# A change to a kernel

A Trainium2 kernel in Tile for eight cores. Each change is traced through the code before it is run; then its result is given, and at the end why.

## The inputs

From the reference program:

~~~python
D_MODEL = 1024
BATCH = 1
SEQ = 512
DEPTH = 2
GRID_W = 64
CTX_LEN = 256
HEAD_DIM = 64
NORM_EPS = 1e-6
POOL_WIDTH = D_MODEL // 4
POOL_WINDOWS = (2, 4, 8, 16)
POOL_GROUP = POOL_WIDTH // 4
GLA_WIDTH = D_MODEL // 4
GLA_DK = 64
GLA_DV = 64
GLA_HEADS = GLA_WIDTH // GLA_DV
GLA_GATE_RANK = 16
GLA_GATE_NORM = 16.0
GLA_CHUNK = 64
ATTN_WIDTH = D_MODEL // 2
ATTN_Q_HEADS = ATTN_WIDTH // HEAD_DIM
ATTN_KV_HEADS = ATTN_Q_HEADS // 4
ATTN_KV_WIDTH = ATTN_KV_HEADS * HEAD_DIM
Q_BLOCK = 128
ROPE_THETA = 10000.0
MLP_HIDDEN = 4 * D_MODEL
IN_SIZES = (POOL_WIDTH,
            GLA_HEADS * GLA_DK, GLA_HEADS * GLA_DK,
            GLA_WIDTH, GLA_WIDTH,
            GLA_GATE_RANK, GLA_GATE_RANK,
            ATTN_WIDTH, ATTN_KV_WIDTH, ATTN_KV_WIDTH)
IN_WIDTH = sum(IN_SIZES)
MIX_WIDTH = POOL_WIDTH + GLA_WIDTH + ATTN_WIDTH
kernel_name = "hybrid_pool_gla_gqa_prefix_dit"
_drawn_inputs = setup_float32
def setup_float32(seed: int = 0) -> dict:
    key = jax.random.key(0)
    ks = jax.random.split(key, 20)
    D = D_MODEL
    nrm = lambda k, shape, scale: jax.random.normal(k, shape, jnp.float32) * scale
    return {
        "x": nrm(ks[0], (BATCH, SEQ, D), 1.0),
        "c": nrm(ks[1], (BATCH, D), 1.0),
        "ctx": nrm(ks[2], (BATCH, CTX_LEN, D), 1.0),
        "c_ctx": nrm(ks[3], (D,), 1.0),
        "w_mod": nrm(ks[4], (DEPTH, D, 6 * D), 0.5 * D ** -0.5),
        "b_mod": nrm(ks[5], (DEPTH, 6 * D), 0.01),
        "g_mix": 1.0 + nrm(ks[6], (DEPTH, D), 0.05),
        "w_in": nrm(ks[7], (DEPTH, D, IN_WIDTH), D ** -0.5),
        "w_pool": nrm(ks[8], (DEPTH, 4, POOL_GROUP, POOL_GROUP), POOL_GROUP ** -0.5),
        "s_pool": 1.0 + nrm(ks[9], (DEPTH, POOL_WIDTH), 0.1),
        "w_gate": nrm(ks[10], (DEPTH, 2, GLA_GATE_RANK, GLA_HEADS * GLA_DK), GLA_GATE_RANK ** -0.5),
        "b_gate": nrm(ks[11], (DEPTH, 2, GLA_HEADS * GLA_DK), 0.1),
        "g_gla": 1.0 + nrm(ks[12], (DEPTH, GLA_DV), 0.05),
        "g_q": 1.0 + nrm(ks[13], (DEPTH, HEAD_DIM), 0.05),
        "g_k": 1.0 + nrm(ks[14], (DEPTH, HEAD_DIM), 0.05),
        "w_out": nrm(ks[15], (DEPTH, MIX_WIDTH, D), MIX_WIDTH ** -0.5),
        "g_mlp": 1.0 + nrm(ks[16], (DEPTH, D), 0.05),
        "w_up": nrm(ks[17], (DEPTH, D, MLP_HIDDEN), D ** -0.5),
        "w_down": nrm(ks[18], (DEPTH, MLP_HIDDEN, D), MLP_HIDDEN ** -0.5),
        "g_final": 1.0 + nrm(ks[19], (D,), 0.05),
    }
def setup_float32(seed=0):
    import zlib
    import numpy as np
    out = dict(_drawn_inputs(seed))
    spreads = {}
    factors = {'ctx': 2.845,
     'g_mix': 3.336,
     's_pool': 3.017,
     'b_gate': 8.0,
     'g_gla': 8.0,
     'g_q': 8.0,
     'g_k': 8.0,
     'g_mlp': 3.409}
    for name, (base, spread) in spreads.items():
        noise = np.random.default_rng([zlib.crc32(name.encode()), seed]).standard_normal(out[name].shape)
        drawn = base * np.exp(spread * noise) if base else spread * noise
        out[name] = __import__('jax').numpy.asarray(drawn.astype(out[name].dtype))
    for name, factor in factors.items():
        out[name] = (out[name] * factor).astype(out[name].dtype)
    return out
def setup_inputs():
    return {k: jnp.asarray(v).astype(jnp.bfloat16) for k, v in setup_float32(0).items()}
~~~

## The kernel

This version passes the check below.

~~~python
import math
import numpy as np
from concourse import mybir
import concourse.bass as bass
RG = [list(range(8))]
F32, F16, BF16 = mybir.dt.float32, mybir.dt.float16, mybir.dt.bfloat16
U16 = mybir.dt.uint16
ACTF = mybir.ActivationFunctionType
ALU = mybir.AluOpType
AX = mybir.AxisListType
CORES = ("core_a", "core_b", "hbm")
SC = 16.0
EPS = 1e-6
def input_shard_spec():
    return {
        "x": (None, None, CORES),
        "ctx": (None, None, CORES),
        "b_mod": (None, None),
        "g_mix": (None, CORES),
        "g_mlp": (None, CORES),
        "g_final": (CORES,),
        "s_pool": (None, CORES),
        "w_up": (None, None, CORES),
        "w_down": (None, CORES, None),
        "w_out": (None, None, CORES),
    }
def _tables():
    t = np.arange(512)
    rows, cols = t // 64, t % 64
    inv = 10000.0 ** (-np.arange(0, 32, 2) / 32.0)
    ar, ac = rows[:, None] * inv, cols[:, None] * inv
    perm = np.concatenate([np.arange(16, 32), np.arange(0, 16), np.arange(48, 64), np.arange(32, 48)])
    cos = np.concatenate([np.cos(ar), np.cos(ar), np.cos(ac), np.cos(ac)], 1).T
    sin = np.concatenate([-np.sin(ar), np.sin(ar), -np.sin(ac), np.sin(ac)], 1).T
    sin = sin[perm]
    cossin = np.stack([np.concatenate([cos, cos], 0), np.concatenate([sin, sin], 0)], 1)
    rot = np.zeros((128, 128), np.float32)
    for h in (0, 64):
        rot[h + perm, h + np.arange(64)] = 1.0
    ident = np.eye(128, dtype=np.float32)
    band = np.zeros((4, 128, 5, 128), np.float32)
    for g, w in enumerate((2, 4, 8, 16)):
        n = 384
        tt = np.arange(n)
        lo = np.clip(tt - w // 2, 0, n - 1)
        hi = np.clip(tt + w // 2 - 1, 0, n - 1)
        m = ((tt[None] >= lo[:, None]) & (tt[None] <= hi[:, None])) / (hi - lo + 1)[:, None] - np.eye(n)
        b = lambda s, o: m[o * 128:(o + 1) * 128, s * 128:(s + 1) * 128].T
        band[g] = np.stack([b(0, 1), b(2, 1), b(0, 0), b(1, 1), b(2, 2)], 1)
    mask = np.zeros((128, 6, 64), np.uint16)
    j = np.arange(128) % 64
    mask[:] = (j[:, None] > np.arange(64)[None])[:, None, :]
    jj, ii = np.arange(128)[:, None], np.arange(128)[None]
    same = (jj // 64) == (ii // 64)
    jc, ic = jj % 64, ii % 64
    trif = same * ((jc <= ic) * 1.0 - (jc <= 31))
    trib = same * ((jc <= 31) * 1.0 - (jc < ic))
    ch = (jj // 64) == np.arange(2)[None]
    g4 = np.concatenate([ch * (jc <= 31), ch * (jc > 31)], 1)
    f16 = np.float16
    return dict(cossin=cossin.astype(f16),
                ri=np.concatenate([rot, ident, trif, trib, g4], 1).astype(f16),
                band=band.astype(f16).reshape(4, 128, 640), mask=mask.reshape(128, 384))
def kernel(tc, ins, outs):
    nc = tc.nc
    V, S, T, G, Y = nc.vector, nc.scalar, nc.tensor, nc.gpsimd, nc.sync
    tb = {k: nc.inline_tensor(v, name="tb_" + k) for k, v in _tables().items()}
    pid = nc.partition_id()
    h, e, kvh = pid // 2, pid % 2, pid // 4
    S.preload_act_table_set("natural_log_exp_and_others")
    LAT, CTX = (0, 512), (512, 256)
    HA, HB = (0, 256), (256, 256)
    with tc.sbuf_pool(name="cst", bufs=1) as cp, tc.sbuf_pool(name="wk", bufs=1) as wk, \
            tc.psum_pool(name="pm", bufs=2) as pm:
        def ct(name, shape, dt=F32):
            return cp.tile(shape, dt, name=name)
        def st(name, shape, dt=F32, bufs=1, tag=None):
            return wk.tile(shape, dt, name=name, tag=tag or name, bufs=bufs)
        def ps(name, tag, shape=(128, 512), dt=F32):
            return pm.tile(list(shape), dt, name=name, tag=tag)
        ri = ct("ri", [128, 516], F16)
        cc = ct("cc", [16, 128], BF16)
        xin = ct("xin", [128, 6, 128], BF16)
        vec = ct("vec", [20, 128], BF16)
        wm, wi = {}, {}
        wo = [ct(f"wo{l}", [128, 8, 128], BF16) for l in range(2)]
        wu, wd = {}, {}
        wg = ct("wg", [32, 2, 128], BF16)
        bg = ct("bg", [1, 2, 4, 128], BF16)
        wp = ct("wp", [128, 2, 32], BF16)
        gfb = ct("gfb", [128, 128], BF16)
        cossin = ct("cossin", [128, 2, 512], F16)
        band = ct("band", [128, 5, 128], F16)
        mask = ct("mask", [128, 6, 64], U16)
        wmr = [ins["w_mod"][l].rearrange("(k p) (s c) -> p s k c", p=128, s=6) for l in range(2)]
        def load_wm(q, l, j, hold=None):
            wm[l, j] = st(f"wm{l}{j}", [128, 8, 128], BF16, bufs=4, tag="wm")
            if hold is not None:
                G.tensor_copy(wm[l, j][0:1, 0, 0:1], hold)
            q.dma_start(out=wm[l, j][:], in_=wmr[l][:, j, :, bass.ds(pid * 128, 128)])
        def load_wi(q, l, part=(0, 10), hold=None):
            if l not in wi:
                wi[l] = st(f"wi{l}", [128, 8, 512], BF16, tag="wi")
            w, r = wi[l], ins["w_in"][l].rearrange("(k p) c -> p k c", p=128)
            slices = [(0, 32, None), (32, 32, pid * 32 + 1024), (64, 64, h * 64), (128, 64, h * 64 + 256), (192, 64, h * 64 + 512),
                      (256, 64, pid * 64 + 1312), (320, 64, kvh * 64 + 1824), (384, 64, kvh * 64 + 1952),
                      (448, 32, pid * 32 + 768), (480, 32, h * 64 - e * 32 + (768 + 32))]
            for c, n, off in slices[part[0]:part[1]]:
                if hold is not None:
                    V.tensor_copy(w[0:1, 0, c:c + 1], hold)
                q.dma_start(out=w[:, :, c:c + n], in_=r[:, :, 1280:1312] if off is None else r[:, :, bass.ds(off, n)])
        def load_wo(q, l, hold):
            for lo, w, base in ((0, 32, 0), (32, 32, 256), (64, 64, 512)):
                G.tensor_copy(wo[l][lo:lo + 1, 0, 0:1], hold)
                q.dma_start(out=wo[l][lo:lo + w], in_=ins["w_out"][l, base:base + 8 * w, :].rearrange("(r p) c -> p r c", p=w))
        def load_ud(q, l, hold=None):
            wu[l] = st(f"wu{l}", [128, 8, 512], BF16, tag="wu")
            wd[l] = st(f"wd{l}", [128, 4, 1024], BF16, tag="wd")
            if hold is not None:
                G.tensor_copy(wu[l][0:1, 0, 0:1], hold)
                G.tensor_copy(wd[l][0:1, 0, 0:1], hold)
            q.dma_start(out=wu[l][:], in_=ins["w_up"][l].rearrange("(k p) c -> p k c", p=128))
            q.dma_start(out=wd[l][:], in_=ins["w_down"][l].rearrange("(k p) c -> p k c", p=128))
        V.memset(vec[:], 0.0)
        V.memset(wg[:], 0.0)
        Y.dma_start(out=cc[0:8, :], in_=ins["c"].rearrange("o (k p) -> (o k) p", p=128))
        S.dma_start(out=cc[8:16, :], in_=ins["c_ctx"].rearrange("(k p) -> k p", p=128))
        S.dma_start(out=ri[:], in_=tb["ri"][:, :])
        load_wm(Y, 0, 1)
        load_wm(Y, 0, 0)
        S.dma_start(out=xin[:, 4:6, :], in_=ins["ctx"][0].rearrange("(t p) f -> p t f", p=128))
        S.dma_start(out=xin[:, 0:4, :], in_=ins["x"][0].rearrange("(t p) f -> p t f", p=128))
        Y.dma_start(out=vec[0:12, :], in_=ins["b_mod"].rearrange("l (s f) -> (l s) f", s=6)[:, bass.ds(pid * 128, 128)])
        G.dma_start(out=vec[12:14, :], in_=ins["g_mix"][:, :])
        G.dma_start(out=vec[14:16, :], in_=ins["g_mlp"][:, :])
        G.dma_start(out=vec[16:18, 0:64], in_=ins["g_q"][:, :])
        G.dma_start(out=vec[16:18, 64:128], in_=ins["g_k"][:, :])
        G.dma_start(out=vec[18:20, 0:32], in_=ins["s_pool"][:, :])
        G.dma_start(out=vec[18:20, 32:64], in_=ins["g_gla"][:, bass.ds(e * 32, 32)])
        for d in range(2):
            G.dma_start(out=wg[16 * d:16 * d + 16, :, 64 * d:64 * d + 64],
                        in_=ins["w_gate"][:, d].rearrange("l r c -> r l c")[:, :, bass.ds(h * 64, 64)])
        for l in range(2):
            G.dma_start(out=bg[0:1, l, 0, :].rearrange("o (d c) -> o d c", d=2), in_=ins["b_gate"][l:l + 1, :, bass.ds(h * 64, 64)])
        load_wi(Y, 0)
        rot, idf = ri[:, 0:128], ri[:, 128:256]
        trif, trib, g4 = ri[:, 256:384], ri[:, 384:512], ri[:, 512:516]
        idb = ct("idb", [128, 128], BF16)
        V.tensor_copy(idb[:], idf)
        ones16 = ct("ones16", [1, 128], BF16)
        V.memset(ones16[:], 1.0)
        zero16 = ct("zero16", [1, 64], BF16)
        V.memset(zero16[:], 0.0)
        oneb = ct("oneb", [128, 128], BF16)
        V.memset(oneb[:], 0.0)
        V.memset(oneb[0:64, 0:64], 1.0)
        V.memset(oneb[64:128, 64:128], 1.0)
        onecol = ct("onecol", [128, 1], BF16)
        V.memset(onecol[:], 1.0)
        def cconst(name, val):
            t = ct(name, [128, 1], F32)
            V.memset(t[:], val)
            return t
        c_eps, c_ln16, c_nln16, c_nln8 = (cconst("c_eps", EPS), cconst("c_ln16", math.log(SC)),
                                          cconst("c_nln16", -math.log(SC)), cconst("c_nln8", -math.log(8.0)))
        va = ct("va", [128, 6, 128], F16)
        V.memset(va[:], 1.0)
        vz = ct("vz", [128, 6, 2, 64], F16)
        V.memset(vz[:], 0.0)
        stdz = ct("stdz", [128, 6, 2], F16)
        V.memset(stdz[:], 0.0)
        QT = ct("QT", [65, 768], F16)
        KT = ct("KT", [65, 768], F16)
        V.memset(KT[64:65, :], 64.0)
        gam = ct("gam", [128, 12], F32)
        V.memset(gam[:], 0.0)
        U = [ct(f"u{i}", [128, 768], F16) for i in range(4)]
        u4, u1, u2, u3 = U
        qh, kh, kT = ct("qh", [128, 768], BF16), ct("kh", [128, 768], BF16), ct("kT", [128, 768], BF16)
        A = ct("A", [128, 6, 64], BF16)
        T2 = ct("T2", [128, 12, 64], BF16)
        a1, a2 = ct("a1", [128, 12], F32), ct("a2", [128, 12], F32)
        Af = A[:].rearrange("p t i -> p (t i)")
        f, b = slice(0, 64), slice(64, 128)
        ex = ct("ex", [16, 128], F32)
        V.tensor_scalar(out=ex[:], in0=cc[:], scalar1=-80.0, scalar2=None, op0=ALU.max)
        S.activation(ex[:], ex[:], ACTF.Exp, scale=-1.0)
        S.activation(ex[:], ex[:], ACTF.Ln, bias=1.0)
        S.activation(ex[:], ex[:], ACTF.Exp, scale=-1.0)
        sil = ct("sil", [16, 128], F16)
        V.tensor_tensor(out=sil[:], in0=ex[:], in1=cc[:], op=ALU.mult)
        psil = ps("psil", "g", (128, 16), F16)
        T.transpose(psil[:], sil[:], ri[0:16, 128:144])
        silT = ct("silT", [128, 2, 8], F16)
        V.tensor_copy(silT[:].rearrange("p t k -> p (t k)"), psil[:])
        pvec = ps("pvec", "g", (128, 20), BF16)
        T.transpose(pvec[:], vec[:], idb[0:20, 0:20])
        vT = ct("vT", [128, 20], F32)
        V.tensor_copy(vT[:], pvec[:])
        bmf = lambda l, j: vT[:, 6 * l + j:6 * l + j + 1]
        spf = lambda l: vT[0:32, 18 + l:19 + l]
        gglf = lambda l: vT[32:64, 18 + l:19 + l]
        gqk = lambda l: vT[:, 16 + l:17 + l]
        gxs = ct("gxs", [128, 2, 2], F32)
        V.tensor_scalar(out=gxs[:].rearrange("p a b -> p (a b)"), in0=vT[:, 12:16], scalar1=1.0 / SC, scalar2=None, op0=ALU.mult)
        mods = ct("mods", [128, 2, 6, 2], F32)
        gsc = ct("gsc", [128, 2, 2, 2], F32)
        def do_mod(l, js):
            for j in js:
                pmd = ps("pmd", "g")
                for k in range(8):
                    T.matmul(pmd[:, 0:2], lhsT=wm[l, j][:, k, :], rhs=silT[:, :, k], start=k == 0, stop=k == 7)
                V.tensor_scalar(out=mods[:, l, j, :], in0=pmd[:, 0:2], scalar1=bmf(l, j), scalar2=None, op0=ALU.add)
                if j in (1, 4):
                    V.tensor_scalar(out=gsc[:, l, j // 4, :], in0=mods[:, l, j, :], scalar1=1.0,
                                    scalar2=gxs[:, j // 4, l:l + 1], op0=ALU.add, op1=ALU.mult)
        isc = lambda grp: 1 if grp[0] >= 512 else 0
        def put_ss(dst, src):
            d = dst.bitcast(BF16).rearrange("p (t z) -> p t z", z=2)
            V.tensor_copy(d[:, :, 0], src)
            V.tensor_tensor(out=d[:, :, 1], in0=src, in1=d[:, :, 0], op=ALU.subtract)
        def xslab(X, l, which, grp):
            w, nt = grp[1], grp[1] // 128
            slab = st("slab", [128, w + 2 * nt], F16, bufs=2)
            x2 = st("x2", [128, w], BF16, bufs=2)
            S.activation(x2[:], X, ACTF.Square)
            V.tensor_scalar(out=slab[:, 0:w], in0=X, scalar1=gsc[:, l, which, isc(grp):isc(grp) + 1], scalar2=None, op0=ALU.mult)
            pq = ps("pq", "g")
            for t in range(nt):
                T.matmul(pq[:, t:t + 1], lhsT=x2[:, t * 128:(t + 1) * 128], rhs=onecol[:], start=True, stop=True)
            put_ss(slab[:, w:w + 2 * nt], pq[:, 0:nt])
            return slab
        co = [None, None, 0]
        def open_collective(dsts, n):
            co[0] = tc.collective(replica_groups=RG, shared_outs=[d[:] for d in dsts], sems=n)
            co[1], co[2] = co[0].__enter__(), 0
        def close_collective():
            co[0].__exit__(None, None, None)
        def send(dst, src, repeat=None, rearrange=None):
            sem = co[1].sems[co[2]]
            co[2] += 1
            kw = dict(repeat=repeat) if repeat else dict(rearrange=rearrange)
            co[1].remote_dma_broadcast_einops(dst, src, remote_sem=sem, **kw)
            co[1].wait_inc(sem, 16, acquire=[dst])
        AGP = "R p f -> S p R f"
        A2AP = "R p S f -> S p R f"
        def rstats(ssv, nt, scale, odt):
            ms = st("ms", [128, 4], bufs=2)
            V.tensor_reduce(out=ms[:, 0:nt], in_=ssv.rearrange("p r (t z) -> p t r z", z=2), axis=AX.XY, op=ALU.add)
            ln = st("lnms", [128, 4], bufs=2)
            S.activation(ln[:, 0:nt], ms[:, 0:nt], ACTF.Ln, bias=c_eps[:], scale=scale)
            r = st("rt%d" % (odt == F16), [128, 4], odt, bufs=2)
            S.activation(r[:, 0:nt], ln[:, 0:nt], ACTF.Exp, bias=c_ln16[:], scale=-0.5)
            return ln, r
        def rpipe(xg, grp):
            c0, w = grp
            nt, t0 = w // 128, c0 // 128
            ln, r = rstats(xg[:, :, w:w + 2 * nt].bitcast(BF16), nt, 1.0 / 1024, F16)
            S.activation(stdz[:, t0:t0 + nt, isc(grp)], ln[:, 0:nt], ACTF.Exp, bias=c_nln16[:], scale=0.5)
            pr, pd = ps("pr", "g"), ps("pstd", "g")
            for t in range(nt):
                c = slice(t * 128, (t + 1) * 128)
                T.matmul(pr[:, c], lhsT=r[:, t:t + 1].to_broadcast([128, 128]), rhs=idf, start=True, stop=True)
                T.matmul(pd[0:2, c], lhsT=stdz[:, t0 + t, :], rhs=idf, start=True, stop=True)
            rB = st("rB", [128, w], bufs=2)
            S.copy(rB[:], pr[:, 0:w])
            stdr = st("stdr", [2, w], F16, bufs=2)
            V.tensor_copy(stdr[:], pd[0:2, 0:w])
            return rB, stdr
        def shiftw(shc, w, name, mts=(0, 1, 2, 3), sw=None):
            sw = sw or st(name, [2, 512], F16)
            n, m0 = len(mts), mts[0]
            pw = ps("pshw", "g")
            for mt in mts:
                for k in range(8):
                    T.matmul(pw[:, 2 * mt:2 * mt + 2], lhsT=w[:, k, mt * 128:(mt + 1) * 128], rhs=shc[:, k, :], start=k == 0, stop=k == 7)
            col = st("shcol", [128, 8], F16, bufs=2)
            V.tensor_copy(col[:, 2 * m0:2 * (m0 + n)], pw[:, 2 * m0:2 * (m0 + n)])
            pr_ = ps("pshr", "g")
            for mt in mts:
                T.matmul(pr_[0:2, mt * 128:(mt + 1) * 128], lhsT=col[:, 2 * mt:2 * mt + 2], rhs=idf, start=True, stop=True)
            V.tensor_copy(sw[:, m0 * 128:(m0 + n) * 128], pr_[0:2, m0 * 128:(m0 + n) * 128])
            return sw
        def prefix(l, grp, xg, shw):
            c0, w = grp
            ps_ = {}
            def product(mt):
                p = ps_[mt] = ps("pin", "a" if mt % 2 else "m")
                for k in range(8):
                    T.matmul(p[:, 0:w], lhsT=wi[l][:, k, mt * 128:(mt + 1) * 128], rhs=xg[:, k, 0:w], start=k == 0, stop=False)
            def shifted(mt):
                p = ps_[mt]
                T.matmul(p[:, 0:w], lhsT=shw[-1][:, mt * 128:(mt + 1) * 128], rhs=stdr[:], start=False, stop=True)
                V.tensor_tensor(out=U[mt][:, c0:c0 + w], in0=p[:, 0:w], in1=rB[:], op=ALU.mult)
            product(0)
            rB, stdr = rpipe(xg, grp)
            product(1)
            yield
            shifted(0)
            product(2)
            shifted(1)
            yield
            product(3)
            shifted(2)
            shifted(3)
        def gla(l, grp, kvp, needq, mixt):
            c0, w = grp
            t0, nt = c0 // 128, w // 128
            cs = slice(c0, c0 + w)
            x = "C" if c0 >= 512 else "L"
            pz = ps("pz", "g")
            T.matmul(pz[:, 0:w], lhsT=ones16[:], rhs=bg[:, l].rearrange("o r c -> o (r c)")[:, 0:w], start=True, stop=False)
            for t in range(nt):
                T.matmul(pz[:, t * 128:(t + 1) * 128], lhsT=u4[0:32, c0 + t * 128:c0 + (t + 1) * 128], rhs=wg[:, l, :],
                         start=False, stop=t == nt - 1)
            za = st("za" + x, [128, w])
            S.activation(za[:], pz[:, 0:w], ACTF.Abs)
            S.activation(za[:], za[:], ACTF.Exp, scale=-1.0)
            S.activation(za[:], za[:], ACTF.Ln, bias=1.0)
            la = st("la" + x, [128, w], F16)
            V.scalar_tensor_tensor(out=la[:], in0=pz[:, 0:w], scalar=0.0, in1=za[:], op0=ALU.min, op1=ALU.subtract)
            yield
            pD = ps("pD", "g")
            for t in range(nt):
                o = slice(t * 128, (t + 1) * 128)
                lf, lb = la[:, t * 128:t * 128 + 64], la[:, t * 128 + 64:t * 128 + 128]
                T.matmul(pD[f, o], lhsT=lf, rhs=trif, start=True, stop=True)
                T.matmul(pD[b, o], lhsT=lb, rhs=trib, start=True, stop=True)
            Dc = st("za" + x, [128, w])
            V.tensor_scalar(out=Dc[:], in0=pD[:, 0:w], scalar1=1280.0, scalar2=-1280.0, op0=ALU.min, op1=ALU.max)
            Ek = st("Ek" + x, [128, w], BF16)
            S.activation(Ek[:], Dc[:], ACTF.Exp, scale=-1.0 / 16)
            V.tensor_tensor(out=kh[f, cs], in0=u1[64:128, cs], in1=Ek[f, :], op=ALU.mult)
            V.tensor_tensor(out=kh[b, cs], in0=u1[64:128, cs], in1=Ek[b, :], op=ALU.mult)
            if needq:
                Eq = st("Eq" + x, [128, w], BF16)
                S.activation(Eq[:], Dc[:], ACTF.Exp, bias=c_nln8[:], scale=1.0 / 16)
                V.tensor_tensor(out=qh[f, cs], in0=u1[0:64, cs], in1=Eq[f, :], op=ALU.mult)
                V.tensor_tensor(out=qh[b, cs], in0=u1[0:64, cs], in1=Eq[b, :], op=ALU.mult)
            yield
            pkG = ps("pkG", "g")
            pk = pkG[:, 0:256].bitcast(BF16)
            for t in range(nt):
                T.transpose(pk[:, t * 128:(t + 1) * 128], kh[:, c0 + t * 128:c0 + (t + 1) * 128], idb[:])
            for t in range(nt):
                T.matmul(pkG[:, 256 + t * 4:260 + t * 4], lhsT=la[:, t * 128:(t + 1) * 128], rhs=g4, start=True, stop=True)
            S.copy(kT[:, cs], pk[:, 0:w])
            pGv = pkG[:, 256:256 + 4 * nt].rearrange("p (t a c) -> p t a c", a=2, c=2)
            for i, a in enumerate((a1, a2)):
                V.tensor_copy(a[:, 2 * t0:2 * (t0 + nt)].rearrange("p (t c) -> p t c", c=2), pGv[:, :, i, :])
            g12 = st("g12" + x, [128, 12])
            if c0 >= 512:
                es = slice(1, 4)
                V.tensor_tensor(out=g12[f, es], in0=a1[f, 9:12], in1=a2[f, 8:11], op=ALU.add)
                V.tensor_tensor(out=g12[b, es], in0=a2[b, 10:7:-1], in1=a1[b, 11:8:-1], op=ALU.add)
            else:
                es = slice(4, 12)
                V.tensor_tensor(out=g12[f, 4:5], in0=a1[f, 0:1], in1=a2[f, 11:12], op=ALU.add)
                V.tensor_tensor(out=g12[f, 5:12], in0=a1[f, 1:8], in1=a2[f, 0:7], op=ALU.add)
                V.tensor_tensor(out=g12[b, 4:12], in0=a2[b, 7::-1], in1=a1[b, 8:0:-1], op=ALU.add)
            S.activation(gam[:, es], g12[:, es], ACTF.Exp, scale=1.0 / 16)
            e1 = 4 if x == "C" else 12
            if needq:
                gB = st("gB" + x, [128, 32, e1])
                V.tensor_copy(gB[:], gam[:, 0:e1].unsqueeze(1).to_broadcast([128, 32, e1]))
            yield
            if needq:
                pA, pAb = ps("pAf", "g"), ps("pAb", "g")
                for t in range(nt):
                    for par in range(2):
                        c = slice(c0 + (2 * t + par) * 64, c0 + (2 * t + par) * 64 + 64)
                        o = slice(par * 64, par * 64 + 64)
                        T.matmul(pA[o, t * 64:t * 64 + 64], lhsT=kh[f, c], rhs=qh[f, c], start=True, stop=True)
                        T.matmul(pAb[o, t * 64:t * 64 + 64], lhsT=kh[b, c], rhs=qh[b, c], start=True, stop=True)
                na, a0 = nt * 64, t0 * 64
                S.copy(Af[:, a0:a0 + na], pA[:, 0:na])
                V.copy_predicated(Af[:, a0:a0 + na], mask[:].rearrange("p t i -> p (t i)")[:, 0:na], pAb[:, 0:na])
            for ctxpart in ((True, False) if x == "C" and l == 0 else (False,)):
                ne = 4 if ctxpart else 12
                for t in range(t0, t0 + nt):
                    for i in range(2):
                        kvv = kvp[i][:, 384:512] if ctxpart else kvp[i][:, 0:384]
                        kvv = kvv.rearrange("p (d e) -> p e d", e=ne)
                        vs = vz[:, t, :, i * 32:(i + 1) * 32]
                        ef = 2 * t + 5 if t < 4 else 2 * t - 7
                        eb = 11 - 2 * t
                        kf, kb = kT[:, t * 128:t * 128 + 64], kT[:, t * 128 + 64:t * 128 + 128]
                        if ef + 1 < ne:
                            T.matmul(kvv[f, ef:ef + 2, :], lhsT=kf, rhs=vs, start=True, stop=True)
                        else:
                            T.matmul(kvv[f, ef:ef + 1, :], lhsT=kf, rhs=vs[:, 0:1, :], start=True, stop=True)
                        if eb + 1 < ne:
                            T.matmul(kvv[b, eb:eb + 2, :], lhsT=kb, rhs=vs[:, ::-1, :], start=True, stop=True)
                        else:
                            T.matmul(kvv[b, eb:eb + 1, :], lhsT=kb, rhs=vs[:, 1:2, :], start=True, stop=True)
            yield
            if not needq:
                return
            Ts = st("Ts" + x, [128, 2, 32 * e1])
            for i in range(2):
                V.tensor_tensor_scan(out=Ts[:, i, :], data0=kvp[i][:, 384:512] if x == "C" else kvp[i][:, 0:384],
                                     data1=gB[:].rearrange("p d e -> p (d e)"), initial=0.0, op0=ALU.add, op1=ALU.mult)
            Tsv = Ts[:].rearrange("p h (d e) -> p e h d", e=e1)
            T2v = T2[:].rearrange("p c (h d) -> p c h d", h=2)
            if x == "C":
                V.tensor_copy(T2v[f, 8:12], Tsv[f, 0:4])
                V.tensor_copy(T2v[b, 8:12], Tsv[b, 3::-1])
            else:
                V.tensor_copy(T2v[f, 0:8], Tsv[f, 4:12])
                S.copy(T2v[b, 0:8], Tsv[b, 11:3:-1])
            po = ps("po", "g")
            T.matmul(po[0:64, 0:w], lhsT=zero16[:], rhs=bg[:, l].rearrange("o r c -> o (r c)")[:, 0:w], start=True, stop=False)
            cr = range(c0 // 64, (c0 + w) // 64)
            for c in cr:
                os_ = slice(c * 64 - c0, c * 64 - c0 + 64)
                T.matmul(po[0:64, os_], lhsT=vz[:, c // 2, c % 2, :], rhs=A[:, c // 2, :], start=False, stop=False)
            for c in cr:
                os_ = slice(c * 64 - c0, c * 64 - c0 + 64)
                T.matmul(po[0:64, os_], lhsT=T2[:, c, :], rhs=qh[:, c * 64:c * 64 + 64], start=False, stop=c == cr[-1])
            yield
            o2 = st("o2" + x, [64, w], BF16)
            S.activation(o2[:], po[0:64, 0:w], ACTF.Square)
            T.matmul(po[64:96, 0:w], lhsT=oneb[0:64, 0:32], rhs=o2[:], start=True, stop=True)
            rs = st("rs" + x, [64, w])
            o = slice(32, 64)
            S.activation(rs[o, :], po[64:96, 0:w], ACTF.Ln, bias=c_eps[64:96], scale=1.0 / 64)
            S.activation(rs[o, :], rs[o, :], ACTF.Exp, scale=-0.5)
            V.scalar_tensor_tensor(out=rs[o, :], in0=rs[o, :], scalar=gglf(l), in1=sws[x][o, :], op0=ALU.mult, op1=ALU.mult)
            for m0, mt in mixt:
                n = mt.shape[1]
                V.tensor_tensor(out=mt[o, :], in0=po[0:32, m0 - c0:m0 - c0 + n], in1=rs[o, m0 - c0:m0 - c0 + n], op=ALU.mult)
            yield
        def values(l, grp):
            c0, w = grp
            t0, nt = c0 // 128, w // 128
            pv = ps("pv", "m", (128, 512), F16)
            for t in range(nt):
                T.transpose(pv[:, t * 128:(t + 1) * 128], u3[:, c0 + t * 128:c0 + (t + 1) * 128], idf)
            pvv = pv[:, 0:w].rearrange("p (t c) -> p t c", c=128)
            ts = slice(t0, t0 + nt)
            V.tensor_copy(vz[f, ts, 0, :], pvv[f, :, 64:128])
            V.tensor_copy(vz[b, ts, 1, :], pvv[b, :, 64:128])
            S.copy(va[:, ts, 0:64], pvv[:, :, 0:64])
        sws = {}
        def gate(l, grp):
            c0, w = grp
            cs = slice(c0, c0 + w)
            sw = st("sw" + ("C" if c0 >= 512 else "L"), [64, w])
            o = slice(32, 64)
            G.tensor_scalar(out=sw[o, :], in0=u4[o, cs], scalar1=-80.0, scalar2=None, op0=ALU.max)
            S.activation(sw[o, :], sw[o, :], ACTF.Exp, scale=-1.0)
            S.activation(sw[o, :], sw[o, :], ACTF.Ln, bias=1.0)
            S.activation(sw[o, :], sw[o, :], ACTF.Exp, scale=-1.0)
            G.tensor_tensor(out=sw[o, :], in0=u4[o, cs], in1=sw[o, :], op=ALU.mult)
            sws["C" if c0 >= 512 else "L"] = sw
        def qk_prep(l, grp, needq):
            c0, w = grp
            cs = slice(c0, c0 + w)
            x = "C" if c0 >= 512 else "L"
            qk2 = st("qk2" + x, [128, w], BF16)
            S.activation(qk2[:], u2[:, cs], ACTF.Square)
            pss = ps("pss", "a")
            T.matmul(pss[:, 0:w], lhsT=oneb[:], rhs=qk2[:], start=True, stop=True)
            rq = st("rq" + x, [128, w])
            S.activation(rq[:], pss[:, 0:w], ACTF.Ln, bias=c_eps[:], scale=1.0 / 64)
            S.activation(rq[:], rq[:], ACTF.Exp, scale=-0.5)
            tc_ = st("tc" + x, [128, w], F16)
            if c0 < 512:
                V.tensor_tensor(out=tc_[:], in0=u2[:, cs], in1=ctab[l][:, 0, cs], op=ALU.mult)
                ts = st("ts", [128, w], F16)
                V.tensor_tensor(out=ts[:], in0=u2[:, cs], in1=ctab[l][:, 1, cs], op=ALU.mult)
                prt = ps("prt", "a")
                T.matmul(prt[:, 0:w], lhsT=idf, rhs=tc_[:], start=True, stop=False)
                T.matmul(prt[:, 0:w], lhsT=rot, rhs=ts[:], start=False, stop=True)
                src = prt[:, 0:w]
            else:
                V.tensor_scalar(out=tc_[:], in0=u2[:, cs], scalar1=gqk(l), scalar2=None, op0=ALU.mult)
                src = tc_[:]
            V.tensor_tensor(out=KT[0:64, cs], in0=src[64:128, :], in1=rq[64:128, :], op=ALU.mult)
            if needq:
                V.tensor_tensor(out=QT[0:64, cs], in0=src[0:64, :], in1=rq[0:64, :], op=ALU.mult)
        def attend_max(l, grp):
            c0, w = grp
            isctx = c0 >= 512
            mx = st("mx", [128, 2, 2], bufs=2)
            for t in range(2):
                q = QT[0:64, c0 + t * 128:c0 + (t + 1) * 128]
                pc = ps("psc", "m")
                T.matmul(pc[:, 0:256], lhsT=q, rhs=KT[0:64, 512:768], start=True, stop=True)
                V.reduce_max(mx[:, t, 0:1], pc[:, 0:256], axis=AX.X)
                if not isctx:
                    pl = ps("psl", "m")
                    T.matmul(pl[:], lhsT=q, rhs=KT[0:64, 0:512], start=True, stop=True)
                    V.reduce_max(mx[:, t, 1:2], pl[:], axis=AX.X)
            if not isctx:
                V.tensor_tensor(out=mx[:, :, 0], in0=mx[:, :, 0], in1=mx[:, :, 1], op=ALU.max)
            mxh = st("mxh", [128, 2], F16, bufs=2)
            V.tensor_scalar(out=mxh[:], in0=mx[:, :, 0], scalar1=-1.0 / 64, scalar2=None, op0=ALU.mult)
            yield
            pmx = ps("pmx", "m")
            for t in range(2):
                T.matmul(pmx[64:65, t * 128:(t + 1) * 128], lhsT=mxh[:, t:t + 1], rhs=idf, start=True, stop=True)
            V.tensor_copy(QT[64:65, c0:c0 + 256], pmx[64:65, 0:256])
        def attend_pv(l, grp, mixt):
            c0, w = grp
            isctx = c0 >= 512
            pO = ps("pO", "m" if isctx else "kv")
            kts = ((4, 5),) if isctx else ((4, 5), (0, 1), (2, 3))
            prs = []
            def pv(pair, pr_):
                for i, kt in enumerate(pair):
                    T.matmul(pO[:, 0:256], lhsT=va[:, kt, :], rhs=pr_[:, i * 256:(i + 1) * 256], start=kt == 4, stop=kt == kts[-1][1])
            for pair in kts:
                pst = ps("pst", "a")
                for i, kt in enumerate(pair):
                    T.matmul(pst[:, i * 256:(i + 1) * 256], lhsT=KT[0:65, kt * 128:(kt + 1) * 128], rhs=QT[0:65, c0:c0 + 256], start=True, stop=True)
                pr_ = st("prob", [128, 512], F16, bufs=3)
                S.activation(pr_[:], pst[:], ACTF.Exp, scale=0.125)
                prs.append((pair, pr_))
                if len(prs) > 1:
                    pv(*prs[-2])
            pv(*prs[-1])
            yield
            rec = st("rec", [128, 256])
            S.activation(rec[b, :], pO[b, 0:256], ACTF.Ln)
            S.activation(rec[b, :], rec[b, :], ACTF.Exp, scale=-1.0)
            V.tensor_tensor(out=mixt[b, :], in0=pO[f, 0:256], in1=rec[b, :], op=ALU.mult)
        def pool_mix(l, grp, mixt):
            c0, w = grp
            t0, nt = c0 // 128, w // 128
            ppw = ps("ppw", "m")
            for t in range(nt):
                T.matmul(ppw[:, t * 32:(t + 1) * 32], lhsT=u4[64:128, c0 + t * 128:c0 + (t + 1) * 128], rhs=wp[64:128, l, :], start=True, stop=True)
            pw = st("pw", [128, nt, 32], F16, bufs=2)
            S.copy(pw[:].rearrange("p t d -> p (t d)"), ppw[:, 0:nt * 32])
            py = ps("py", "m")
            for t in range(nt):
                srcs = [(t, 2 if t == 0 else (4 if t == nt - 1 else 3))]
                if t > 0:
                    srcs.append((t - 1, 0))
                if t < nt - 1:
                    srcs.append((t + 1, 1))
                for i, (s_, bi) in enumerate(srcs):
                    T.matmul(py[0:32, t * 128:(t + 1) * 128], lhsT=pw[:, s_, :], rhs=band[:, bi, :], start=i == 0, stop=i == len(srcs) - 1)
            for m0, mt in mixt:
                n = mt.shape[1]
                S.activation(mt[0:32, :], py[0:32, m0 - c0:m0 - c0 + n], ACTF.Copy, scale=spf(l))
        def outproj(l, grp, mg, X):
            c0, w = grp
            p = ps("pwo", "g")
            for k in range(8):
                T.matmul(p[:, 0:w], lhsT=wo[l][:, k, :], rhs=mg[:, k, :], start=k == 0, stop=k == 7)
            X2 = st("X2", [128, w], bufs=3)
            V.scalar_tensor_tensor(out=X2[:], in0=p[:, 0:w], scalar=mods[:, l, 2, isc(grp):isc(grp) + 1], in1=X, op0=ALU.mult, op1=ALU.add)
            return X2
        def mlp(l, g, xg2, shw2):
            grp = GR[g]
            c0, w = grp
            hid = st("hid", [128, 4, w], BF16, bufs=2)
            pus = {}
            def up(m):
                p = pus[m] = ps("pu", "a" if m % 2 else "m")
                for k in range(8):
                    T.matmul(p[:, 0:w], lhsT=wu[l][:, k, m * 128:(m + 1) * 128], rhs=xg2[:, k, 0:w], start=k == 0, stop=False)
            def act(m):
                p = pus[m]
                T.matmul(p[:, 0:w], lhsT=shw2[:, m * 128:(m + 1) * 128], rhs=stdr[:], start=False, stop=True)
                rl_ = st("relu", [128, w], bufs=2)
                S.activation(rl_[:], p[:, 0:w], ACTF.Relu)
                V.scalar_tensor_tensor(out=hid[:, m, :], in0=p[:, 0:w], scalar=0.0, in1=rl_[:], op0=ALU.max, op1=ALU.mult)
            up(0)
            rB, stdr = rpipe(xg2, grp)
            up(1)
            up(2)
            act(0)
            up(3)
            act(1)
            act(2)
            act(3)
            r2g[g] = st("r2g", [128, w], bufs=3)
            V.scalar_tensor_tensor(out=r2g[g][:], in0=rB[:], scalar=mods[:, l, 5, isc(grp):isc(grp) + 1], in1=rB[:], op0=ALU.mult, op1=ALU.mult)
            yield
            hp[g] = st("hp", [128, 8, w], BF16)
            pds = {}
            def down(m, ks):
                if m not in pds:
                    pds[m] = ps("pd", "a" if m % 2 else "m")
                for k in ks:
                    T.matmul(pds[m][:, 0:w], lhsT=wd[l][:, k, m * 128:(m + 1) * 128], rhs=hid[:, k, :], start=k == 0, stop=k == 3)
                if 3 in ks:
                    if m % 2:
                        V.tensor_copy(hp[g][:, m, :], pds[m][:, 0:w])
                    else:
                        S.copy(hp[g][:, m, :], pds[m][:, 0:w])
            for m in range(4):
                down(m, (0, 1, 2))
            for m in range(4):
                down(m, (3,))
            yield
            for m in range(4, 8):
                down(m, (0, 1, 2, 3))
        def mlp_sum(grp, hr, r2g, X2, name):
            w = grp[1]
            p = ps("psum", "g")
            for k in range(8):
                T.matmul(p[:, 0:w], lhsT=idb[:], rhs=hr[:, k, :], start=k == 0, stop=k == 7)
            X3 = st(name, [128, w])
            V.tensor_tensor(out=X3[:], in0=p[:, 0:w], in1=r2g[:], op=ALU.mult)
            V.tensor_tensor(out=X3[:], in0=X3[:], in1=X2[:], op=ALU.add)
            return X3
        def rx(name, w, dt=F16, bufs=1, tag=None):
            return st(name, [128, 8, w], dt, bufs=bufs, tag=tag)
        GR = {"C": CTX, "A": HA, "B": HB}
        xg0 = {"C": rx("xg0C", 260, tag="xgC"), "L": rx("xg0L", 520, tag="xgL")}
        xg1 = {g: rx("xg1" + g, 260) for g in "CAB"}
        mg0 = {g: rx("mg0" + g, 256, tag="mg" + g) for g in "CAB"}
        xm0 = {g: rx("xm0" + g, 260, tag="xm" + g) for g in "CAB"}
        hr0 = {g: rx("hr0" + g, 256, BF16, tag="hr" + g) for g in "CAB"}
        shc = {(l, j): rx(f"shc{l}{j}", 2) for l in range(2) for j in (0, 3)}
        open_collective([*xg0.values(), *xg1.values(), *mg0.values(), *xm0.values(), *hr0.values(), *shc.values()], 18)
        ET = mybir.EngineType
        MAN = {ET.PE, ET.DVE, ET.Activation, ET.Pool}
        do_mod(0, (1,))
        def send_shift(l, j):
            s = st("shs", [128, 2], F16, bufs=2)
            V.tensor_copy(s[:], mods[:, l, j, :])
            send(shc[l, j][:], s[:], repeat=AGP)
        px = [ps("px", "m", (128, 512), BF16) for _ in range(2)]
        X = {}
        slabs = {}
        pool_order = tc.manual_schedule(engines={ET.Pool})
        pool_order.__enter__()
        for i, (g, grp) in enumerate((("C", CTX), ("L", LAT))):
            c0, w = grp
            for t in range(w // 128):
                T.transpose(px[i][:, t * 128:(t + 1) * 128], xin[:, c0 // 128 + t, :], idb[:])
            slabs[g] = xslab(px[i][:, 0:w], 0, 0, grp)
            if g == "C":
                send(xg0[g][:], slabs[g][:], repeat=AGP)
                do_mod(0, (0,))
        send_shift(0, 0)
        send(xg0["L"][:], slabs["L"][:], repeat=AGP)
        X["C"] = st("X0C", [128, 256])
        S.copy(X["C"][:], px[0][:, 0:256])
        XL = st("X0L", [128, 512])
        S.copy(XL[:], px[1][:])
        hold = xg0["C"][0:1, 0, 0:1]
        G.dma_start(out=wp[64:128, :, :], in_=ins["w_pool"][:, bass.ds(h, 1)].rearrange("l o c d -> (o c) l d")[:, :, bass.ds(e * 32, 32)])
        G.dma_start(out=mask[:].rearrange("p t i -> p (t i)"), in_=tb["mask"][:, :])
        G.dma_start(out=band[:].rearrange("p a b -> p (a b)"), in_=tb["band"][bass.ds(h, 1)].rearrange("o p f -> (o p) f"))
        G.dma_start(out=gfb[:], in_=ins["g_final"].rearrange("(o f) -> o f", o=1).to_broadcast([128, 128]))
        load_wm(Y, 0, 3, hold)
        G.tensor_copy(cossin[0:1, 0, 0:1], hold)
        Y.dma_start(out=cossin[:], in_=tb["cossin"][:, :, :])
        load_wm(Y, 0, 2, hold)
        load_wm(Y, 0, 4, hold)
        load_wo(Y, 0, hold)
        load_ud(Y, 0, hold)
        load_wm(Y, 0, 5)
        load_wo(Y, 1, hold)
        for j in (1, 0, 3, 2):
            load_wm(Y, 1, j)
        load_wi(Y, 1)
        for j in (4, 5):
            load_wm(Y, 1, j)
        pool_order.__exit__(None, None, None)
        V.tensor_copy(bg[:, :, 1, :], bg[:, :, 0, :])
        V.tensor_copy(bg[:, :, 2:4, :], bg[:, :, 0:2, :])
        def rope_table(l):
            c = st("ctab", [128, 2, 512], F16)
            G.tensor_scalar(out=c[:], in0=cossin[:], scalar1=gqk(l), scalar2=None, op0=ALU.mult)
            return c
        ctab = {0: rope_table(0)}
        kv_of = {}
        def kv_tiles(l):
            kvp = [ps("kv0", "kv"), ps("kv1", "kv")]
            for i in range(2):
                V.memset(kvp[i][:, 0:384].rearrange("p (d e) -> p e d", e=12)[:, 0, :], 0.0)
                if l == 0:
                    V.memset(kvp[i][:, 384:512].rearrange("p (d e) -> p e d", e=4)[:, 0, :], 0.0)
            return kvp
        def run(*gens):
            gens = list(gens)
            while gens:
                for g in list(gens):
                    if next(g, "end") == "end":
                        gens.remove(g)
        def warm(n, rhs, tag):
            p = ps("warm", tag)
            for _ in range(n):
                T.matmul(p[:], lhsT=idb[:], rhs=rhs, start=True, stop=True)
        mixt = {g: st("mix" + g, [128, 256], F16, bufs=1) for g in "CAB"}
        both = [(0, mixt["A"]), (256, mixt["B"])]
        shw = []
        fX = {"C": prefix(0, CTX, xg0["C"], shw), "L": prefix(0, LAT, xg0["L"], shw)}
        X2, hp, r2g = {}, {}, {}
        def post_mix(l, g, mg, xm, Xg):
            X2[g] = outproj(l, GR[g], mg, Xg)
            slab = xslab(X2[g][:], l, 1, GR[g])
            send(xm[:], slab[:], repeat=AGP)
        def post_mlp(l, g):
            X[g] = mlp_sum(GR[g], hr0[g], r2g[g], X2[g], "X1" + g)
            slab = xslab(X[g][:], 1, 0, GR[g])
            send(xg1[g][:], slab[:], repeat=AGP)
        def finish_(gen):
            for _ in gen:
                pass
        XA = {"C": X["C"][:], "A": XL[:, 0:256], "B": XL[:, 256:512]}
        man = tc.manual_schedule(engines=MAN)
        man.__enter__()
        warm(9, xin[:, 0:4, :].rearrange("p t f -> p (t f)"), "kv")
        next(fX["C"])
        shw.append(shiftw(shc[0, 0], wi[0], "shw1"))
        next(fX["C"])
        kvp = kv_tiles(0)
        gC, gL = gla(0, CTX, kvp, True, [(512, mixt["C"])]), gla(0, LAT, kvp, True, both)
        next(gC)
        next(fX["C"], None)
        values(0, CTX)
        gate(0, CTX)
        next(gC)
        pool_mix(0, CTX, [(512, mixt["C"])])
        next(fX["L"])
        qk_prep(0, CTX, True)
        next(gC)
        do_mod(0, (3, 2, 4))
        next(fX["L"])
        next(gC)
        next(gL)
        send_shift(0, 3)
        gate(0, LAT)
        mC, mA, mB = (attend_max(0, GR[g]) for g in "CAB")
        next(mC)
        next(gC)
        next(fX["L"], None)
        finish_(mC)
        next(gL)
        next(gC)
        pC, pA_, pB_ = (attend_pv(0, GR[g], mixt[g]) for g in "CAB")
        qk_prep(0, LAT, True)
        next(pC)
        values(0, LAT)
        finish_(pC)
        send(mg0["C"][:], mixt["C"][:], repeat=AGP)
        next(gL)
        pool_mix(0, LAT, both)
        next(gL)
        next(mA)
        post_mix(0, "C", mg0["C"], xm0["C"], XA["C"])
        next(gL)
        finish_(mA)
        next(pA_)
        next(mB)
        next(gL)
        finish_(pA_)
        send(mg0["A"][:], mixt["A"][:], repeat=AGP)
        finish_(mB)
        do_mod(0, (5,))
        shw2 = shiftw(shc[0, 3], wu[0], "shw2")
        fC, fA, fB = (mlp(0, g, xm0[g], shw2) for g in "CAB")
        next(pB_)
        finish_(pB_)
        send(mg0["B"][:], mixt["B"][:], repeat=AGP)
        next(fC)
        post_mix(0, "A", mg0["A"], xm0["A"], XA["A"])
        next(fC)
        post_mix(0, "B", mg0["B"], xm0["B"], XA["B"])
        do_mod(1, (1, 0, 3, 2))
        send_shift(1, 0)
        send_shift(1, 3)
        finish_(fC)
        send(hr0["C"][:], hp["C"][:], rearrange=A2AP)
        do_mod(1, (4, 5))
        next(fA)
        post_mlp(0, "C")
        finish_(fA)
        send(hr0["A"][:], hp["A"][:], rearrange=A2AP)
        next(fB)
        next(fB)
        post_mlp(0, "A")
        finish_(fB)
        send(hr0["B"][:], hp["B"][:], rearrange=A2AP)
        shw = []
        fX = {g: prefix(1, GR[g], xg1[g], shw) for g in "CAB"}
        next(fX["C"])
        shw.append(shiftw(shc[1, 0], wi[1], "shw1"))
        next(fX["C"])
        kvp = kv_tiles(1)
        gC = gla(1, CTX, kvp, False, None)
        post_mlp(0, "B")
        next(gC)
        next(fX["C"], None)
        values(1, CTX)
        load_ud(Y, 1, xg1["A"][0:1, 0, 0:1])
        ctab[1] = rope_table(1)
        next(fX["A"])
        next(gC)
        next(fX["A"])
        next(gC)
        next(fX["A"], None)
        finish_(gC)
        next(fX["B"])
        qk_prep(1, CTX, False)
        next(fX["B"])
        mixt = {g: st("mix" + g, [128, 256], F16, bufs=1) for g in "AB"}
        both = [(0, mixt["A"]), (256, mixt["B"])]
        gL = gla(1, LAT, kvp, True, both)
        next(gL)
        next(fX["B"], None)
        next(gL)
        values(1, LAT)
        pool_mix(1, LAT, both)
        man.__exit__(None, None, None)
        close_collective()
        mg1 = {g: rx("mg1" + g, 256, tag="mg" + g) for g in "AB"}
        xm1 = {g: rx("xm1" + g, 260, tag="xm" + g) for g in "AB"}
        hr1 = {g: rx("hr1" + g, 256, BF16, tag="hr" + g) for g in "AB"}
        fg = {"A": rx("fgA", 260, tag="xgC"), "B": rx("fgB", 260, tag="xgL")}
        open_collective([*mg1.values(), *xm1.values(), *hr1.values(), *fg.values()], 8)
        qk_prep(1, LAT, True)
        next(gL)
        gate(1, LAT)
        mA, mB = attend_max(1, HA), attend_max(1, HB)
        next(gL), next(gL)
        next(mA)
        run(gL)
        with tc.manual_schedule(engines=MAN):
            shw2 = shiftw(shc[1, 3], wu[1], "shw2")
            pA_, pB_ = (attend_pv(1, GR[g], mixt[g]) for g in "AB")
            finish_(mA)
            next(mB)
            next(pA_)
            finish_(mB)
            finish_(pA_)
            send(mg1["A"][:], mixt["A"][:], repeat=AGP)
            next(pB_)
            finish_(pB_)
            send(mg1["B"][:], mixt["B"][:], repeat=AGP)
            warm(4, qh[:, 0:512], "kv")
            post_mix(1, "A", mg1["A"], xm1["A"], X["A"][:])
            post_mix(1, "B", mg1["B"], xm1["B"], X["B"][:])
            warm(5, qh[:, 0:512], "kv")
            for g in "AB":
                finish_(mlp(1, g, xm1[g], shw2))
                send(hr1[g][:], hp[g][:], rearrange=A2AP)
        id32 = ct("id32", [128, 128], F32)
        V.tensor_copy(id32[:], idf)
        for g in "AB":
            X3 = mlp_sum(GR[g], hr1[g], r2g[g], X2[g], "X1" + g)
            fs = st("fs", [128, 260], F16, bufs=2)
            x2 = st("x2", [128, 256], BF16, bufs=2)
            S.activation(x2[:], X3[:], ACTF.Square)
            pq = ps("pq", "g")
            pxo = ps("pxo", "g")
            for t in range(2):
                c = slice(t * 128, (t + 1) * 128)
                T.transpose(pxo[:, c], X3[:, c], id32[:])
                T.matmul(pq[:, t:t + 1], lhsT=x2[:, c], rhs=onecol[:], start=True, stop=True)
            V.scalar_tensor_tensor(out=fs[:, 0:256].rearrange("p (t f) -> p t f", f=128), in0=pxo[:, 0:256].rearrange("p (t f) -> p t f", f=128),
                                   scalar=1.0 / SC, in1=gfb[:].unsqueeze(1).to_broadcast([128, 2, 128]), op0=ALU.mult, op1=ALU.mult)
            put_ss(fs[:, 256:260], pq[:, 0:2])
            send(fg[g][:], fs[:], repeat=AGP)
        close_collective()
        ov = outs[0][0].rearrange("(t p) f -> t p f", p=128)
        for i, g in enumerate("AB"):
            ln, r = rstats(fg[g][:, :, 256:260].bitcast(BF16), 2, 1.0 / 1024, F32)
            ot = st("ot" + g, [128, 2, 1024], BF16, tag="mg" + g)
            for t in range(2):
                V.tensor_scalar(out=ot[:, t, :].rearrange("p (r f) -> p r f", f=128), in0=fg[g][:, :, t * 128:(t + 1) * 128],
                                scalar1=r[:, t:t + 1], scalar2=None, op0=ALU.mult)
                (S if t else Y).dma_start(out=ov[2 * i + t], in_=ot[:, t, :])
~~~

## The check

Each version is built for the chip and then run in the instruction-level simulator with its race detector on. The run must end, and the outputs must be finite and agree with the reference within bounds. A version can fail by a data race, a semaphore race, a deadlock, NaN or inf, wrong values, a read of memory that it has not written, or a refusal by the build. The simulator fills memory that was never written with NaN and refuses most reads of bytes that still belong to an earlier tile. Tile gives a tile its slot at its first write; tiles of one tag take their slots in the order in which the code first writes them, while other ready work may be reordered; a deadlock over slots is found when the kernel is built. The race detector takes semaphore waits and drains, with what follows from them, as order. Queue order serves between TensorE's matmuls and transposes, except in the row-tile case below; on another engine it does not order a compute instruction's write after an earlier compute instruction's read, whatever the distance. It also counts as data races, when nothing orders them, two engines on one PSUM bank and 32-partition quadrant, reads included; two matmuls from different row tiles of one tiling mode into one bank and quadrant; and two Pool instructions in which different Q7 cores both read or both write the same 16 partitions, the cores being counted from each operand's start partition. A wait on an engine's compute instruction covers its earlier compute instructions. Most reads of SBUF or PSUM bytes last written under another tensor's name are refused, padding included.

## Change 1, to the kernel above

~~~diff
--- before.py
+++ after.py
@@ -570,11 +570,15 @@
                 V.scalar_tensor_tensor(out=hid[:, m, :], in0=p[:, 0:w], scalar=0.0, in1=rl_[:], op0=ALU.max, op1=ALU.mult)
             up(0)
             rB, stdr = rpipe(xg2, grp)
+            yield
             up(1)
+            yield
             up(2)
             act(0)
+            yield
             up(3)
             act(1)
+            yield
             act(2)
             act(3)
             r2g[g] = st("r2g", [128, w], bufs=3)
@@ -592,13 +596,19 @@
                         V.tensor_copy(hp[g][:, m, :], pds[m][:, 0:w])
                     else:
                         S.copy(hp[g][:, m, :], pds[m][:, 0:w])
-            for m in range(4):
-                down(m, (0, 1, 2))
-            for m in range(4):
-                down(m, (3,))
+            down(0, (0, 1, 2))
+            down(1, (0, 1, 2))
+            yield
+            down(0, (3,))
+            down(2, (0, 1, 2))
+            down(1, (3,))
+            down(3, (0, 1, 2))
+            down(2, (3,))
+            down(3, (3,))
             yield
             for m in range(4, 8):
                 down(m, (0, 1, 2, 3))
+                yield
         def mlp_sum(grp, hr, r2g, X2, name):
             w = grp[1]
             p = ps("psum", "g")
@@ -663,7 +673,6 @@
         load_wi(Y, 1)
         for j in (4, 5):
             load_wm(Y, 1, j)
-        pool_order.__exit__(None, None, None)
         V.tensor_copy(bg[:, :, 1, :], bg[:, :, 0, :])
         V.tensor_copy(bg[:, :, 2:4, :], bg[:, :, 0:2, :])
         def rope_table(l):
@@ -702,11 +711,14 @@
             X[g] = mlp_sum(GR[g], hr0[g], r2g[g], X2[g], "X1" + g)
             slab = xslab(X[g][:], 1, 0, GR[g])
             send(xg1[g][:], slab[:], repeat=AGP)
+        def adv(gen, n):
+            for _ in range(n):
+                next(gen)
         def finish_(gen):
             for _ in gen:
                 pass
         XA = {"C": X["C"][:], "A": XL[:, 0:256], "B": XL[:, 256:512]}
-        man = tc.manual_schedule(engines=MAN)
+        man = tc.manual_schedule(engines={ET.PE, ET.DVE, ET.Activation})
         man.__enter__()
         warm(9, xin[:, 0:4, :].rearrange("p t f -> p (t f)"), "kv")
         next(fX["C"])
@@ -749,34 +761,40 @@
         post_mix(0, "C", mg0["C"], xm0["C"], XA["C"])
         next(gL)
         finish_(mA)
+        do_mod(0, (5,))
+        shw2 = shiftw(shc[0, 3], wu[0], "shw2")
+        fC, fA, fB = (mlp(0, g, xm0[g], shw2) for g in "CAB")
         next(pA_)
         next(mB)
+        next(fC)
         next(gL)
+        next(fC)
         finish_(pA_)
         send(mg0["A"][:], mixt["A"][:], repeat=AGP)
         finish_(mB)
-        do_mod(0, (5,))
-        shw2 = shiftw(shc[0, 3], wu[0], "shw2")
-        fC, fA, fB = (mlp(0, g, xm0[g], shw2) for g in "CAB")
+        next(fC)
         next(pB_)
+        next(fC)
         finish_(pB_)
         send(mg0["B"][:], mixt["B"][:], repeat=AGP)
         next(fC)
+        next(fC)
         post_mix(0, "A", mg0["A"], xm0["A"], XA["A"])
         next(fC)
+        next(fC)
+        next(fC)
         post_mix(0, "B", mg0["B"], xm0["B"], XA["B"])
+        finish_(fC)
+        send(hr0["C"][:], hp["C"][:], rearrange=A2AP)
         do_mod(1, (1, 0, 3, 2))
         send_shift(1, 0)
         send_shift(1, 3)
-        finish_(fC)
-        send(hr0["C"][:], hp["C"][:], rearrange=A2AP)
         do_mod(1, (4, 5))
-        next(fA)
+        adv(fA, 6)
         post_mlp(0, "C")
         finish_(fA)
         send(hr0["A"][:], hp["A"][:], rearrange=A2AP)
-        next(fB)
-        next(fB)
+        adv(fB, 7)
         post_mlp(0, "A")
         finish_(fB)
         send(hr0["B"][:], hp["B"][:], rearrange=A2AP)
@@ -811,6 +829,7 @@
         values(1, LAT)
         pool_mix(1, LAT, both)
         man.__exit__(None, None, None)
+        pool_order.__exit__(None, None, None)
         close_collective()
         mg1 = {g: rx("mg1" + g, 256, tag="mg" + g) for g in "AB"}
         xm1 = {g: rx("xm1" + g, 260, tag="xm" + g) for g in "AB"}
~~~

### Trace

1. Hunks in order.
   - `mlp`, up phase: four new `yield`s, after `rpipe`, `up(1)`, `act(0)` and `act(1)`. Touches PSUM tags `m`, `a` and `g`, and how long `rB`, `stdr` and `hid` live.
   - `mlp`, down phase: the k=3 matmuls are interleaved with the others, with one yield after the first two partials and one after each of m=4..7. Tags `m`, `a`; SBUF `hp`.
   - `pool_order.__exit__` is removed from after the weight loads.
   - `adv` is added; `man` loses Pool from its engine set.
   - Main sequence: `do_mod(0, (5,))`, `shiftw` and the creation of `fC` move up to just after `finish_(mA)`; `next(fC)` calls are spread among attention pieces; `send(hr0["C"])` goes ahead of the layer-1 mods; `adv(fA, 6)` and `adv(fB, 7)` appear.
   - `pool_order.__exit__` is placed after `man.__exit__`.

2. Yield count of the new `mlp`. 1: `up(0)` and `rpipe`. 2: `up(1)`. 3: `up(2)`, `act(0)`. 4: `up(3)`, `act(1)`. 5: `act(2)`, `act(3)`, `r2g`. 6: partials of down 0 and 1. 7: down 0 to 3 closed. 8 to 11: down 4 to 7. The `next(fC)` calls before `finish_(fC)` number 2+1+1+2+3 = 9, so `finish_` still has down 6 and 7 to do. `adv` of 6 and of 7 stays below 11, so no StopIteration escapes.

3. Down phase alone. m=0 takes `m`, m=1 takes `a`. After the yield, `down(0, (3,))` closes m=0, `down(2)` takes the second `m` slot, `down(1, (3,))` closes m=1, and `down(3)` takes the second `a` slot. Each group is in its own tile, and `start=k == 0`, `stop=k == 3` remain in k order 0,1,2,3. At most two `m` and two `a` are open. This order is sound by itself.

4. `hp` has one buffer. `send(hr0["C"])` is coded before `adv(fA, 6)`, and the first write of `hp["A"]` is the copy in `down(0, (3,))`, part of the seventh trip, inside `finish_(fA)`. `hp["B"]` is first written in trip 7 of `adv(fB, 7)`, after `send(hr0["A"])`. Slot order and send order agree.

5. Pool. `pool_order` is entered first and left last, with `man` nested inside and disjoint engines, so the two close in stack order. The newly ordered Pool instruction outside the old two regions is `rope_table(0)`, which reads `cossin`, loaded by a Y DMA issued earlier, and `vT`. Pool work before it depends on `xg0["C"]` and on a `wm` slot freed by `do_mod(0, (1,))`, all earlier. Whether the builder accepts nested manual schedules is not printed.

6. Now the moved main sequence, tag by tag. `pm` has `bufs=2` and four tags, `g`, `m`, `a`, `kv`, two slots each. That is all 8 banks the Trainium skill gives per partition, so no tag has a third slot.
   - `kv`: `pO` in `next(pA_)` needs a slot of `kvp`. The last readers are the scans in the fifth step of `gL`, which is coded before `next(pA_)`. Closed.
   - `m`: `next(mB)` writes `psc` and `psl`, each released by its own `reduce_max`; then `up(0)` of `fC` holds one `m`. `finish_(mB)` needs one for `pmx`, released by the copy into `QT`. In between, the second `next(fC)` takes `a` for `up(1)`. One `m` slot is free for `pmx`. Closed.
   - `a`: `pB_`'s three `pst` tiles come after the third `next(fC)`, when `up(1)` holds one `a`. They rotate through the other slot, each released by its Exp before the next but one write. The `pv` matmul order puts `pst` of the next pair ahead of `pv`, and Exp does not depend on `pv`, so this advances.

7. Tag `g` is the remaining question: is any `g` tile open across the new `next(fC)`? Count the `next(gL)` calls. First: after `gC`'s fourth. Second: after `finish_(mC)`. Third: after `send(mg0["C"])`. Fourth: after `pool_mix(0, LAT, both)`. Fifth: after `post_mix(0, "C", ...)`. Sixth: after `next(mB)` and now `next(fC)`.

8. What does the fifth step leave open? `gla`'s yields are after `la`, after `qh`, after `gB`, after the kv matmuls, after the `po` accumulation, and after `mt`. So step five executes `po = ps("po", "g")`, writes it, and yields. Step six reads it: `S.activation(o2[:], po[0:64, 0:w], ACTF.Square)`, then `T.matmul(po[64:96, 0:w], ...)`, and finally the `V.tensor_tensor` into `mt`. Therefore `po` owns one `g` slot from the fifth to the sixth `next(gL)`.

9. What now runs between them? `finish_(mA)` uses `m` only. `do_mod(0, (5,))` needs one `g` (`pmd`), released by the DVE copy into `mods`. `shiftw` needs `pshw`, read into `col`, then `pshr`, one after the other; both pass through the single remaining slot. `next(pA_)` uses `kv` and `a`, `next(mB)` uses `m`. Then the first `next(fC)` runs `up(0)` and `rpipe(xg2, grp)`.

10. `rpipe`: `pr, pd = ps("pr", "g"), ps("pstd", "g")`, then, with w=256 and nt=2, PE order is pr[0:128], pd[0:128], pr[128:256], pd[128:256]. `pr` takes the free `g` slot at its first matmul. `pd`'s first matmul needs another one. The two slots are held by `po` and `pr`.
    - `pr` is released only after `S.copy(rB[:], pr[:, 0:w])`, which needs pr[128:256], behind the blocked pd[0:128] on PE.
    - `po` is released only after step six, whose `T.matmul(po[64:96, 0:w], ...)` is also behind it on PE.

11. Can PE take step six first? `man` still lists `ET.PE`, `ET.DVE` and `ET.Activation`, and `next(gL)` is coded after this `next(fC)`, so a manually scheduled PE keeps that order. DVE and Activation cannot free `po` either, since its last reads need `rs`, computed from the po[64:96] matmul. The cycle closes: pd waits for a slot, both owners wait for PE work behind pd. Before the change, only `finish_(mA)`, `next(pA_)` and `next(mB)` stood between the fifth and sixth steps, none with `g`.

12. Other places, briefly. `stdr` and `rB` have two buffers, and no other `rpipe` runs during `fC`. `post_mix(0, "A")` uses `g` in sequence for `pwo` and `pq`, with `po` gone by then. `adv(fA, 6)` leaves one `m` and one `a` open, while `post_mlp` needs only `g`.

13. Weighing: the three-tiles-in-two-slots cycle on `g` is certain on every schedule the manual order permits, and it should be met when the kernel is built, before any simulation. A refusal of nested manual schedules is only possible. The forecast is a deadlock over PSUM slots, at `pstd` in the first `next(fC)` while `po` of layer 0's LAT group is live.

Verdict before the run: it deadlocks (chance of passing: 4 in 100).

### Result

The version deadlocked.

~~~text
concourse.bass_interp.DeadlockException: Deadlock detected!
Tile wm14_356 (needed by I-357, InstDMACopy from kernel.py::100) is waiting for a slot of tag 'wm' of pool 'wk' (bufs=4); all of that tag's slots are held by wm10_339, wm11_337, wm12_343, wm13_341.
Tile pstd_1048 (needed by I-1050, InstMatmult from kernel.py::264) is waiting for a slot of tag 'g' of pool 'pm' (bufs=2); all of that tag's slots are held by po_918, pr_1047.
If the tiles on a line above must be live at the same time, raise bufs= for their tag or give some of them another tag.
Core 0, ins I-359, InstDMACopy from kernel.py::100 deadlocked waiting for instruction I-357, InstDMACopy from kernel.py::100 to start in instruction I-359
Core 0, ins I-1051, InstMatmult from kernel.py::263 deadlocked waiting for instruction I-1050, InstMatmult from kernel.py::264 to start in instruction I-1051
Core 0, ins I-1052, InstMatmult from kernel.py::264 deadlocked waiting for instruction I-1051, InstMatmult from kernel.py::263 to start in instruction I-1052
Core 0, ins I-1052, InstMatmult from kernel.py::264 deadlocked waiting for instruction I-1050, InstMatmult from kernel.py::264 to start in instruction I-1052
Core 0, ins I-1054, InstTensorCopy from kernel.py::266 deadlocked waiting for instruction I-1051, InstMatmult from kernel.py::263 to complete in instruction I-1054
Core 0, ins I-1056, InstTensorCopy from kernel.py::268 deadlocked waiting for instruction I-1050, InstMatmult from kernel.py::264 to complete in instruction I-1056
Core 0, ins I-1056, InstTensorCopy from kernel.py::268 deadlocked waiting for instruction I-1052, InstMatmult from kernel.py::264 to complete in instruction I-1056
Core 0, ins I-1058, InstActivation from kernel.py::422 deadlocked waiting for instruction I-1054, InstTensorCopy from kernel.py::266 to start in instruction I-1058
[cut]
~~~

## Trying a fix

Steps 8 to 10 found it: `pstd_1048`, needed by I-1050, waits on tag `g`, bufs=2, held by `po_918` and `pr_1047`. The `wm14_356` line follows, since `do_mod(1, ...)` is coded behind. The sixth `next(gL)` must come before `rpipe`.

~~~diff
--- before.py
+++ after.py
@@ -767,6 +767,6 @@
         next(pA_)
         next(mB)
+        next(gL)
         next(fC)
-        next(gL)
         next(fC)
         finish_(pA_)
~~~

Step six of `gL` now finishes every read of `po` before `rpipe` takes its two `g` slots. The nine `next(fC)` calls stay nine. Open `pu` tiles leave one `m` slot for `pmx` and one `a` slot for the `pst` rotation, and `hp` keeps its order. The `wm` wait should end once the layer-1 mods run. What remains is a hidden race or refusal around the longer Pool region, which looks unlikely. Chance of passing: 88 in 100.

The patched version passed the check.

The run confirms that with the sixth `next(gL)` ahead of the first `next(fC)` both waits of the message are gone, the `wm` one too, and no hidden fault shows; the patched version was not run on a chip. The patch cures the fault. It gives up one interleaving, the first piece of `fC` between steps five and six of `gL`. Putting `next(gL)` before `next(mB)` looks possible too, but is untested.

## Why change 1 failed

The rule is a count: tiles of one tag that must be live together may not outnumber its `bufs`, here two by `pm`'s `bufs=2`, when what frees them stands behind the waiting matmul on a PE that `man` keeps in code order. The message gives the count: one tile waiting, two owners and `bufs=2`. Its printed chain shows `rpipe`'s later matmuls held behind I-1050; that step six's matmul stands there too follows from the code. Before the change the mlp pieces began only after the sixth step, when `po` was done.

On a chip. The build stops while the instructions are being ordered, so no program exists and nothing reaches a chip.

The trace in hindsight. Right cause: steps 7 to 11 hold, and the message names the same three tiles. Two phrases are loose. In step 6, "before the next but one write" is too weak: while `up(1)` holds one `a` slot, each `pst` must be released by its Exp before the very next `pst` is written, which it is, so the conclusion stands. Step 8 lists the `po[64:96]` matmul among the reads of `po`, but it writes there. The trace did not foresee the `wm14` line, which went away with the cycle. Step 5 left open whether nested manual schedules are accepted; the patched version keeps that nesting and passes, which settles that they are. It keeps the down-phase order of step 3 too.

To carry over. When a piece of a generator is moved between two trips of another under a manual PE order, list the PSUM tiles the other leaves live across its yield, add those the moved piece holds at once in the same tag, and compare with `bufs`.
